# A change to a kernel

A Trainium2 kernel in Tile. Each change is traced through the code before it is run; then its result is given, and at the end why.

## The inputs

From the reference program:

~~~python
D_MODEL = 1024
BATCH = 1
SEQ = 2048
DEPTH = 1
DEC_BATCH = 8
DEC_SEQ = 16
PAST_LEN = 2048
CHUNK = 64
A_HEADS = 4
A_DK = 128
A_DV = 128
A_WIDTH = A_HEADS * A_DV
CONV_W = 4
B_HEADS = 8
B_DH = 64
B_WIDTH = B_HEADS * B_DH
BAND_CHUNKS = 8
BAND_PAST = BAND_CHUNKS * CHUNK
REL_MAX = 4 * CHUNK
REL_SIZE = REL_MAX + CHUNK
MIX_WIDTH = A_WIDTH + B_WIDTH
D_FF = 4 * D_MODEL
EPS = 1e-6
QA = 0
KA = QA + A_HEADS * A_DK
VA = KA + A_HEADS * A_DK
GA = VA + A_WIDTH
BA = GA + A_WIDTH
AA = BA + A_HEADS
QB = AA + A_HEADS
KB = QB + B_WIDTH
VB = KB + B_WIDTH
IN_COLS = VB + B_WIDTH
CONV_CH = GA - QA
kernel_name = "hybrid_gdn_chunkband_stream_step"
_drawn_inputs = setup_inputs
def setup_inputs(seed: int = 0) -> dict:
    key = jax.random.key(seed)
    ks = jax.random.split(key, 24)
    f32 = jnp.float32
    def nrm(k, shape, s):
        return jax.random.normal(k, shape, f32) * s
    band_len = min(BAND_PAST, PAST_LEN)
    dt = jnp.exp(jax.random.uniform(ks[16], (DEPTH, A_HEADS), f32, math.log(1e-3), math.log(1e-1)))
    return {
        "x_prompt": nrm(ks[0], (BATCH, SEQ, D_MODEL), 1.0),
        "x_sample": nrm(ks[1], (DEC_BATCH, DEC_SEQ, D_MODEL), 1.0),
        "state_conv": nrm(ks[2], (DEPTH, DEC_BATCH, CONV_W - 1, CONV_CH), 1.0),
        "state_gdn": nrm(ks[3], (DEPTH, DEC_BATCH, A_HEADS, A_DK, A_DV), 0.5),
        "cache_k_band": nrm(ks[4], (DEPTH, DEC_BATCH, band_len, B_HEADS, B_DH), 1.0),
        "cache_v_band": nrm(ks[5], (DEPTH, DEC_BATCH, band_len, B_HEADS, B_DH), 1.0),
        "c_prompt": nrm(ks[6], (BATCH, D_MODEL), 1.0),
        "c_sample": nrm(ks[7], (DEC_BATCH, D_MODEL), 1.0),
        "w_mod": nrm(ks[8], (DEPTH, D_MODEL, 6 * D_MODEL), D_MODEL ** -0.5),
        "b_mod": nrm(ks[9], (DEPTH, 6 * D_MODEL), 0.01),
        "norm1_g": 1.0 + nrm(ks[10], (DEPTH, D_MODEL), 0.1),
        "norm2_g": 1.0 + nrm(ks[11], (DEPTH, D_MODEL), 0.1),
        "w_in": nrm(ks[12], (DEPTH, D_MODEL, IN_COLS), D_MODEL ** -0.5),
        "conv_w": nrm(ks[13], (DEPTH, CONV_W, CONV_CH), CONV_W ** -0.5),
        "a_log": jnp.log(jax.random.uniform(ks[14], (DEPTH, A_HEADS), f32, 1.0, 16.0)),
        "dt_bias": dt + jnp.log(-jnp.expm1(-dt)),
        "gdn_norm_g": 1.0 + nrm(ks[15], (DEPTH, A_DV), 0.1),
        "qn_g": 1.0 + nrm(ks[17], (DEPTH, B_DH), 0.1),
        "kn_g": 1.0 + nrm(ks[18], (DEPTH, B_DH), 0.1),
        "rel_bias": nrm(ks[19], (DEPTH, B_HEADS, REL_SIZE), 0.5),
        "w_out": nrm(ks[20], (DEPTH, MIX_WIDTH, D_MODEL), MIX_WIDTH ** -0.5),
        "w_up": nrm(ks[21], (DEPTH, D_MODEL, D_FF), D_MODEL ** -0.5),
        "w_down": nrm(ks[22], (DEPTH, D_FF, D_MODEL), D_FF ** -0.5),
    }
def setup_inputs(seed=0):
    import zlib
    import numpy as np
    out = dict(_drawn_inputs(seed))
    spreads = {}
    factors = {'b_mod': 2.961, 'qn_g': 8.0, 'rel_bias': 3.622}
    for name, (base, spread) in spreads.items():
        noise = np.random.default_rng([zlib.crc32(name.encode()), seed]).standard_normal(out[name].shape)
        drawn = base * np.exp(spread * noise) if base else spread * noise
        out[name] = __import__('jax').numpy.asarray(drawn.astype(out[name].dtype))
    for name, factor in factors.items():
        out[name] = (out[name] * factor).astype(out[name].dtype)
    return out
~~~

## The kernel

This version passes the check below. Parts that the changes do not touch are left out, as marked.

~~~python
from contextlib import ExitStack
import concourse.bass as bass
import concourse.tile as tile
from concourse import mybir
from concourse.masks import make_identity
from concourse._compat import with_exitstack
F32 = mybir.dt.float32
F32R = mybir.dt.float32r
AF = mybir.ActivationFunctionType
ALU = mybir.AluOpType
AX = mybir.AxisListType.X
P = 128
D = 1024
KT = 8
SEQ = 2048
NTILE = 16
SMP = 16
NB = 8
SL = 16
AH = 4
BH = 8
DH = 64
FF = 4096
QB0 = 2056
GA0 = 1536
REL = 320
EXT = 768
# ... lines 28 to 39 stand in the diff
    return bass.AP(tensor=ap.tensor, offset=ap.offset, ap=dims)
def dram_ap(ap, offset, dims):
    return bass.AP(tensor=ap.tensor, offset=ap.offset + offset, ap=[list(d) for d in dims])
class Trunk:
    def __init__(self, ctx, tc, ins, outs):
        self.ctx, self.tc, self.nc = ctx, tc, tc.nc
        self.i, self.o = ins, outs
        nc = self.nc
        self.const = ctx.enter_context(tc.tile_pool(name="const", bufs=1))
        self.wp = ctx.enter_context(tc.tile_pool(name="wp", bufs=1))
        self.small = ctx.enter_context(tc.tile_pool(name="small", bufs=1))
        self.gp = ctx.enter_context(tc.tile_pool(name="psg", bufs=GP, space=bass.MemoryType.PSUM))
        d = lambda name, shape, dt=F32: nc.dram_tensor(name, shape, dt).ap()
        self.s_gate = d("s_gate", (2, 1 + NB, D))
        self.s_ext = d("s_ext", (BH, EXT))
        self.s_oa = d("s_oa", (NTILE + 1, P, 4, P))
        self.s_ob = d("s_ob", (NTILE + 1, P, 4, P))
        self.s_A = d("s_A", (len(BLOCKS1), 4, AH, 4, 32, 32))
        self.s_U = d("s_U", (len(BLOCKS1), 4, AH, 4, 32, 32))
        self.s_kt, self.s_vt, self.s_sg = (d(n, (NTILE + 1, P, AH * P)) for n in ("s_kt", "s_vt", "s_sg"))
        self.s_bias = d("s_bias", (BH, P, 640))
        self.s_bs = d("s_bs", (BH, SL, 528))
        self.s_kv = d("s_kv", (BH, P, NTILE, 2, P))
        self.s_q = d("s_q", (NTILE + 1, P, BH * DH))
        self.s_kn = d("s_kn", (P, BH * DH))
# ... lines 65 to 68 left out
    def tt(self, out, in0, in1, op, eng=None):
        (eng or self.nc.vector).tensor_tensor(out, in0, in1, op)
    def ts(self, out, in0, s1, op0, s2=None, op1=None, eng=None):
        e = eng or self.nc.vector
        if s2 is None:
            e.tensor_scalar(out, in0, s1, None, op0)
        else:
            e.tensor_scalar(out, in0, s1, s2, op0, op1)
    def act(self, out, in_, func, **kw):
        self.nc.scalar.activation(out, in_, func, **kw)
# ... lines 79 to 86 left out
    def split(self, hi, lo, src, lo_eng=None):
        self.nc.scalar.copy(hi, src)
        self.tt(lo, src, hi.bitcast(F32), ALU.subtract, eng=lo_eng)
    def later(self, fn, lag=1):
        self.deferred.append([lag, fn])
    def queue(self, gen, steps, key=None, lane=0):
        self.lanes[lane].append((key, gen))
# ... lines 94 to 97 left out
    def lane_step(self, lane):
        q = self.lanes[lane]
        while q:
# ... lines 101 to 103 left out
            q.pop(0)
        self.pending[lane] = 0
    def fill_step(self):
        for lane in (2, 1, 0):
            self.lane_step(lane)
    def drain_to(self, key):
        while any(k == key for q in self.lanes for k, _ in q):
            self.fill_step()
    def drain(self):
        while any(self.lanes):
            self.fill_step()
    def tick(self, cost=0):
        if any(self.lanes):
            self.fill_acc += cost * self.fill_rate
            while self.fill_acc >= 1.0:
                self.fill_acc -= 1.0
                self.fill_step()
# ... lines 121 to 129 left out
    def mm3(self, out, lh, ll, rh, rl, first, last):
        mm = self.nc.tensor.matmul
        mm(out, lh, rh, start=first, stop=False)
# ... lines 133 to 159 left out
    def constants(self):
        nc, c = self.nc, self.const
        self.ident = c.tile([P, P], F32, name="ident")
        make_identity(nc, self.ident)
        self.identr = c.tile([P, P], F32R, name="identr")
        nc.scalar.copy(self.identr, self.ident)
        self.sel = c.tile([P, 1 + NB], F32, name="sel")
        self.tt(self.sel, self.ident[:, 0:1 + NB], self.ident[:, 32:33 + NB], ALU.add)
        for g in (64, 96):
            self.tt(self.sel, self.sel, self.ident[:, g:g + 1 + NB], ALU.add)
# ... lines 170 to 174 left out
    def norm_rstd(self, ss, n, scale, name):
        t = self.small.tile([P, n], F32, tag="rstd", name=name, bufs=4)
        self.ts(t, ss, scale, ALU.mult, EPS, ALU.add)
        self.powr(t, t, -0.5)
        return t
    def modulation_start(self, first, tiles, p0):
        nc, i = self.nc, self.i
        R = 1 + NB
        self.modT = self.const.tile([P, 4, KT, R], F32, name="modT")
        self.cT = self.p1.tile([P, KT, 32], F32, name="cT")
# ... lines 185 to 194 stand in the diff
                nc.sync.dma_start(gains[8:16], i["norm2_g"][0].rearrange("(a b) -> a b", b=P))
                rows = p0.tile([P, 2, D], F32, name="rows")
                nc.gpsimd.memset(rows, 0.0)
                for k, sec in enumerate(dict.fromkeys(c[0] for c in first)):
                    nc.sync.dma_start(rows[0:R, k], dram_ap(i["b_mod"], sec * D, [[0, R], [1, D]]))
        th = p0.tile([P, D], F32, name="cth")[0:R]
        self.act(th, crow, AF.Tanh, scale=0.5)
        self.ts(crow, crow, 0.5, ALU.mult)
        self.stt(crow, th, 1.0, crow, ALU.add, ALU.mult)
        pt = self.pa.tile([P, 512], F32, tag="pa", name="pt")
        for k in range(KT):
            nc.tensor.transpose(pt[:, k * R:(k + 1) * R], crow[:, k * P:(k + 1) * P], self.ident[0:R, 0:R])
        nc.vector.memset(self.cT, 0.0)
        nc.vector.tensor_copy(self.cT[:, :, 0:R], pt[:, 0:KT * R].rearrange("p (k r) -> p k r", r=R))
        self.rowT = self.const.tile([P, 16], F32, name="rowT")
        pr = self.pa.tile([P, 512], F32, tag="pa", name="ptr")
# ... lines 211 to 232 stand in the diff
            rv = self.mod_load(*c, self.hp.tile([P, D], F32, tag="x", name="rawx", bufs=self.nx))
            self.later(lambda: self.mod_chunk(*c, rv), 2)
    def mod_load(self, sec, q, u, raw):
        c0 = sec * D + q * 256
        rv = raw.rearrange("p (a b) -> p a b", a=4)
        self.nc.sync.dma_start(rv, self.i["w_mod"][0][u * 512:(u + 1) * 512, c0:c0 + 256].rearrange("(k p) c -> p k c", p=P))
        return rv
    def mod_mm(self, ps, rv, u, first, last):
        for j in range(4):
            self.nc.tensor.matmul(ps[32 * j:32 * j + 32], self.cT[:, 4 * u + j], rv[:, j], start=first, stop=last)
    def mod_chunk(self, sec, q, u, rv):
        nc, i = self.nc, self.i
        R = 1 + NB
        if u == 0:
            self.mrow = self.cp.tile([P, 256], F32, tag="mrow", name="mrow", bufs=1)
            nc.gpsimd.memset(self.mrow, 0.0)
            nc.sync.dma_start(self.mrow[0:R], dram_ap(i["b_mod"], sec * D + q * 256, [[0, R], [1, 256]]))
        row = self.mrow
        ps = self.pa.tile([P, 512], F32, tag="pa", name="mps")[:, 0:256]
        self.mod_mm(ps, rv, u, True, True)
        self.tt(row, row, ps, ALU.add)
        if u:
            self.mod_finish(sec, q, row, self.pa, "pa")
    def mod_finish(self, sec, q, row, pool, tag):
        nc = self.nc
        R = 1 + NB
        kind, idx = (("sh", 0), ("sc", 1), ("g", 0), ("sh", 2), ("sc", 3), ("g", 1))[sec]
        pt = pool.tile([P, 512], F32, tag=tag, name="ptm")
        if kind == "g":
            nc.tensor.matmul(pt[0:R, 0:256], self.sel, row, start=True, stop=True)
            nc.vector.tensor_copy(row[0:R], pt[0:R, 0:256])
            nc.sync.dma_start(self.s_gate[idx, :, q * 256:(q + 1) * 256], row[0:R])
            return
        for j in range(2):
            nc.tensor.matmul(pt[:, j * R:(j + 1) * R], row[:, j * P:(j + 1) * P], self.sel, start=True, stop=True)
        pv = pt[:, 0:2 * R].rearrange("p (k r) -> p k r", r=R)
        m = self.modT[:, idx, 2 * q:2 * q + 2]
        if kind == "sc":
            g0 = (0 if idx == 1 else 8) + 2 * q
            self.stt(m, pv, 1.0, bcast(self.rowT[:, g0:g0 + 2], 2, R), ALU.add, ALU.mult)
        else:
            nc.vector.tensor_copy(m, pv)
    def x_src(self, t):
# ... lines 276 to 313 stand in the diff
            x = self.hp.tile([P, D], F32, tag="x", name="x", bufs=self.nx)
            nc.sync.dma_start(x, self.x_src(t))
        mv = self.small.tile([P, 2], F32, tag="bmv", name="bmv", bufs=2)
        if st is None:
            st = self.small.tile([P, 2, 6], F32, tag="bst", name="bst", bufs=NT2)
            for u in range(2):
                nc.vector.bn_stats(st[:, u], x[:, u * 512:(u + 1) * 512])
        nc.vector.bn_aggr(mv, st)
        ss = self.small.tile([P, 1], F32, tag="ss", name="ss", bufs=4)
        self.stt(ss, mv[:, 0:1], mv[:, 0:1], mv[:, 1:2], ALU.mult, ALU.add)
        r = self.norm_rstd(ss, 1, 1.0, "r")
        if self.inplace:
            self.act(x, x, AF.Copy, scale=r)
            return x
        xn = self.xnp.tile([P, D], F32, tag=self.xntag, name="xn", bufs=self.nxn)
        self.ts(xn, x, r, ALU.mult)
        return xn
    def phase1_consts(self):
# ... lines 332 to 338 left out
        def blockdiag(t):
            v = t.rearrange("p (b s) -> p b s", s=SL)
            sel(v, [[-SL, NB], [0, SL]], 0, 1)
            sel(v, [[SL, NB], [0, SL]], SL - 1, -1)
# ... lines 343 to 357 left out
        sel(bm, [[-SL, NB]], 0, 1)
        sel(bm, [[SL, NB]], SL - 1, -1)
        self.bm8 = bm
        self.gdng = c.tile([P, 1], F32, name="gdng")
        nc.sync.dma_start(self.gdng, dram_ap(i["gdn_norm_g"], 0, [[1, P], [1, 1]]))
        self.ts(self.gdng, self.gdng, 0.5, ALU.mult)
        self.qkg = c.tile([P, 2, DH], F32, name="qkg")
        nc.sync.dma_start(self.qkg[:, 0], dram_ap(i["qn_g"], 0, [[0, P], [1, DH]]))
        nc.sync.dma_start(self.qkg[:, 1], dram_ap(i["kn_g"], 0, [[0, P], [1, DH]]))
        self.ts(self.qkg[:, 0], self.qkg[:, 0], DH ** -0.5, ALU.mult)
        self.alog = c.tile([P, AH], F32, name="alog")
        self.dtb = c.tile([P, AH], F32, name="dtb")
        nc.sync.dma_start(self.alog, dram_ap(i["a_log"], 0, [[0, P], [1, AH]]))
# ... lines 371 to 394 stand in the diff
            w = self.cw[:, c, j:j + 1]
            if j == 0:
                self.act(y, src, AF.Copy, scale=w)
            else:
                self.stt(y, src, w, y, ALU.mult, ALU.add)
    def proj_a(self, tiles, hT, nxt=()):
        nc = self.nc
        n = len(tiles)
        T = n * P
        smp = SMP in tiles
# ... lines 405 to 410 left out
        def gates(half):
            xs = [] if half else [self.normed(None, t) for t in nxt]
            m = 256 + 8 * half
            ws = self.wslices("w_in", 0, GA0 + 256 * half, m, KT, 4)
            for j, tl in enumerate(tiles):
                tmps = self.load_a(nxt[j], xs[j], 0, 1) if j < len(xs) else None
                ps = self.gp.tile([P, 512], F32, tag="g", name="psg")
                for k in range(KT):
                    wh, wl = ws[k]
                    self.mm3(ps[:, 0:m], hT[:, k, 0, j * P:(j + 1) * P], hT[:, k, 1, j * P:(j + 1) * P], wh, wl,
# ... lines 421 to 423 left out
                self.act(th, ps[:, 0:256], AF.Tanh, scale=0.5)
# ... lines 425 to 429 left out
                if tmps:
                    self.load_b(j, tmps)
            for j in range(len(tiles), len(xs)):
                self.load_b(j, self.load_a(nxt[j], xs[j], 0, 1))
        gates(1)
        for h in range(AH):
            kq = self.bp.tile([P, 2, self.nt * P], F32, tag="kq", name="kq", bufs=8)
            blk["kq"].append(kq)
            for sec in (1, 0, 2):
                c = sec * 4 + h
                ws = self.wslices("w_in", 0, c * P, P, KT, KT)
                ps = self.gp.tile([P, 512], F32, tag="g", name="psq")
                pc = ps[:, 4:4 + T]
                for k in range(KT):
                    wh, wl = ws[k]
                    mm = nc.tensor.matmul
                    mm(pc, wh, hT[:, k, 0, 0:T], start=(k == 0), stop=False)
                    mm(pc, wh, hT[:, k, 1, 0:T], start=False, stop=False)
                    mm(pc, wl, hT[:, k, 0, 0:T], start=False, stop=(k == KT - 1))
                self.tick(24 * T)
                dst = kq[:, 1 - sec] if sec < 2 else self.cp.tile([P, self.nt * P], F32, tag="vT", name="vT", bufs=2)
# ... lines 451 to 455 left out
                if smp:
                    pres = self.cp.tile([P, NB, 3 + SL], F32, tag="pres", name="pres", bufs=2)
                    hs = self.hists[:, c].rearrange("p (b w) -> p b w", w=3)
                    pv = pc[:, Tp:T].rearrange("p (b s) -> p b s", s=SL)
                    nc.scalar.copy(pres[:, :, 0:3], hs)
                    nc.scalar.copy(pres[:, :, 3:], pv)
                    nc.scalar.copy(hs, pv[:, :, SL - 3:])
                    self.conv(y[:, Tp:T].rearrange("p (b s) -> p b s", s=SL), pres, c, P, sub=True)
# ... lines 464 to 472 left out
    def qkv_out(self, c, dst, tiles, ssq, ssk):
        nc = self.nc
        n, T, sec, h = len(tiles), len(tiles) * P, c // 4, c % 4
        pt = self.pa.tile([P, 512], F32, tag="pa", name="ptq")
        for j in range(n):
            nc.tensor.transpose(pt[:, j * P:(j + 1) * P], dst[:, j * P:(j + 1) * P], self.ident)
        if sec:
            st = self.cp.tile([P, self.nt * P], F32, tag="kvw", name="kvw", bufs=2)
            nc.scalar.copy(st[:, 0:T], pt[:, 0:T])
            dram = self.s_kt if sec == 1 else self.s_vt
            for j, tl in enumerate(tiles):
                nc.sync.dma_start(dram[tl][:, h * P:(h + 1) * P], st[:, j * P:(j + 1) * P])
        if sec == 2:
# ... lines 486 to 488 left out
        nc.vector.tensor_reduce((ssk if sec else ssq)[:, 0:n, h:h + 1],
# ... lines 490 to 493 left out
        S = [P, self.nt, AH]
# ... lines 495 to 511 left out
        self.act(u, u, AF.Exp, scale=-1.0)
# ... lines 513 to 531 left out
            ps = self.ps.tile([P, 512], F32, tag="ps", name="psd")
# ... lines 533 to 543 left out
    def tmp(self, tag, bufs=1):
        return self.tp.tile([P, 512], F32, tag=tag, name=tag, bufs=bufs)
    def psum(self, name):
        return self.ps.tile([P, 512], F32, tag="ps", name=name)
# ... lines 548 to 626 left out
        self.tt(g4(Ds), g4(E), bcast(strict, 1, AH), ALU.mult, eng=self.nc.gpsimd)
        self.tt(g4(E), g4(E), bcast(incl, 1, AH), ALU.mult)
        return E, Ds
    def gdn_pair(self, blk, j, E, Ds, bi):
        nc, g4 = self.nc, self.g4
        cs = slice(j * P, (j + 1) * P)
        A = g4(self.tmp("A", self.nA))
        for hp in range(2):
# ... lines 635 to 639 left out
            pv = pk.rearrange("p (u a i) -> p u a i", u=2, a=2)
# ... lines 641 to 648 left out
    def solve32(self, n, bi):
        nc = self.nc
        nb = 16 * n
        Z = self.hp.tile([P, D], F32, tag="big", name="Z", bufs=2).rearrange("p (j i) -> p j i", i=32)
# ... lines 653 to 657 left out
        T = self.tmp("Ds").rearrange("p (m i) -> p m i", m=16)
# ... lines 659 to 675 left out
    def gdn_inverse(self, tiles, A):
# ... lines 677 to 679 left out
        big = self.hp.tile([P, D], F32, tag="big", name="TW", bufs=2).rearrange("p (j h i) -> p j h i", j=4, h=AH)
        TW = {j: big[:, n] for n, j in enumerate(js)}
# ... lines 682 to 711 left out
    def gdn_c1(self, blk, j, X):
        g4, mm = self.g4, self.nc.tensor.matmul
        cs = slice(j * P, (j + 1) * P)
# ... lines 715 to 727 left out
        py = self.psum("pY")
# ... lines 729 to 770 left out
        self.act(oT, pt, AF.Copy, scale=self.gdng)
        nc.sync.dma_start(self.s_oa[tl], g4(oT))
    def gdn_sample(self, blk, j, U, ld, qk, prev):
# ... lines 774 to 776 left out
        cs = slice(j * P, (j + 1) * P)
# ... lines 778 to 783 left out
        for h in range(AH + 1):
# ... lines 785 to 790 left out
            if h < AH:
                nsb = self.sample_state(h + 1) if h + 1 < AH else None
                ps = self.psum("psS")
                pv = ps[:, 0:256].rearrange("p (b a s) -> p b a s", a=2, s=SL)
# ... lines 795 to 806 left out
        ps = self.psum("psg8")
# ... lines 808 to 812 left out
        for h in range(AH + 1):
# ... lines 814 to 820 left out
            if h < AH:
                wm = self.big()
                self.tt(wm, bcast(w2[:, h * P:(h + 1) * P], 1, NB), bcast(self.bm8, 2, P), ALU.mult)
                sb = self.sample_state(h)
                self.tt(sb, sb, bcast(eg[:, :, h], 2, P), ALU.mult, eng=nc.gpsimd)
# ... lines 826 to 828 left out
    def big(self):
        return self.hp.tile([P, D], F32, tag="big", name="big", bufs=2).rearrange("p (b v) -> p b v", v=P)
    def sample_state(self, h):
        sb = self.big()
        self.nc.sync.dma_start(sb, self.i["state_gdn"][0, :, h].rearrange("b k v -> k b v"))
        return sb
    def proj_b(self, tiles, hT, nxt=()):
        xs = []
        for sec in (1, 0, 2):
            if sec == 2:
                xs = [self.normed(None, t) for t in nxt]
            for half in range(2):
                ws = self.wslices("w_in", 0, QB0 + sec * 512 + half * 256, 256, KT, 4)
                last = sec == 2 and half
                for j, tl in enumerate(tiles):
                    tmps = self.load_a(nxt[j], xs[j], 0, 1) if last and j < len(nxt) else None
                    self.proj_b_tile(sec, half, tl, hT, j, ws)
                    if tmps:
                        self.load_b(j, tmps)
        for j in range(len(tiles), len(nxt)):
            self.load_b(j, self.load_a(nxt[j], xs[j], 0, 1))
        self.flush()
    def proj_b_tile(self, sec, half, tl, hT, j, ws):
        nc = self.nc
        H = BH // 2
        cs = slice(half * 256, (half + 1) * 256)
        hs = slice(half * H, (half + 1) * H)
        ps = self.gp.tile([P, 512], F32, tag="g", name="psb")[:, 0:256]
        for k in range(KT):
            wh, wl = ws[k]
            self.mm3(ps, hT[:, k, 0, j * P:(j + 1) * P], hT[:, k, 1, j * P:(j + 1) * P], wh, wl, k == 0, k == KT - 1)
        self.tick(24 * 256)
        raw = self.qp.tile([P, 256], F32, tag="qraw", name="qraw", bufs=3)
        rv = raw.rearrange("p (h d) -> p h d", d=DH)
        nc.scalar.copy(raw, ps)
        if sec < 2:
            sq = self.qp.tile([P, 256], F32, tag="sqb", name="sqb", bufs=1)
# ... lines 866 to 868 left out
            self.ts(ss, ss, 1.0 / DH, ALU.mult, EPS, ALU.add)
            self.powr(ss, ss, -0.5)
            self.tt(rv, rv, bcast(ss, 2, DH), ALU.mult)
            self.tt(rv, rv, bcast(self.qkg[:, sec], 1, H), ALU.mult)
        if sec == 0:
            nc.sync.dma_start(self.s_q[tl][:, cs], raw)
            return
        nm = "k" if sec == 1 else "v"
        if tl == SMP:
            nc.sync.dma_start(self.o[nm + "new_sample"][0].rearrange("b s h d -> (b s) (h d)")[:, cs], raw)
            if sec == 1:
                nc.sync.dma_start(self.s_kn[:, cs], raw)
            return
        if tl >= 12:
            nc.sync.dma_start(
                self.o[nm + "band_prompt"][0, 0, (tl - 12) * P:(tl - 11) * P].rearrange("s h d -> s (h d)")[:, cs], raw)
        st = self.qp.tile([P, H, 2, DH], F32R, tag="stk", name="stk", bufs=3)
        self.split(st[:, :, 0], st[:, :, 1], rv)
        if sec == 2:
# ... lines 888 to 890 left out
    def k_out(self, st, hs, tl):
        nc = self.nc
        H = BH // 2
        kT = self.qp.tile([P, H, P], F32R, tag="kTs", name="kTs", bufs=1)
        pt = self.pa.tile([P, 512], F32, tag=self.patag, name="ptk")
# ... lines 896 to 899 left out
    def conv_gen(self):
        nc = self.nc
        for src, w, dst in ((self.hist, 3, self.o["conv_prompt"][0].rearrange("b w c -> (b w) c")),
                            (self.hists, 24, self.o["conv_sample"][0].rearrange("b w c -> (b w) c"))):
            for g in range(3):
                ps = self.ps.tile([P, 512], F32, tag="ps", name="pcs")
                for u in range(4):
                    nc.tensor.transpose(ps[0:w, u * P:(u + 1) * P], src[:, g * 4 + u], self.ident)
# ... lines 908 to 911 left out
    def phase1(self):
        nc, tc = self.nc, self.tc
        with ExitStack() as st:
            P_ = lambda name, **kw: st.enter_context(tc.tile_pool(name=name, bufs=1, **kw))
            right = ExitStack()
            R_ = lambda name, bufs=1, **kw: right.enter_context(tc.tile_pool(name=name, bufs=bufs, side="right", **kw))
            self.p1, self.hp, self.qp = (P_(x) for x in ("p1c", "p1h", "p1q"))
            self.bp = R_("p1b")
            self.ps = R_("p1ps", 3, space=bass.MemoryType.PSUM)
            pst = ExitStack()
            self.pa = pst.enter_context(tc.tile_pool(name="p1pa", bufs=5 - GP, side="right", space=bass.MemoryType.PSUM))
            self.patag = "pa"
            self.nt = max(len(b) for b in BLOCKS1)
# ... lines 925 to 936 stand in the diff
            B = BLOCKS1
# ... lines 938 to 944 stand in the diff
                if bi == 1:
                    self.rel_bias()
                self.drain_to(bi - 2)
                blk = self.proj_a(tiles, self.hT, B[bi + 1] if bi in LATE else ())
                if bi == last:
                    break
                self.gdn(blk, tiles, bi)
                self.pace(0.95 * (cb(bi) * (bi not in LATE) + ca(bi + 1)), 6000)
                if bi not in LATE:
                    self.proj_b(tiles, self.hT, B[bi + 1])
            pst.close()
            self.pa = R_("p1pa2", 1, space=bass.MemoryType.PSUM)
            self.ap2 = R_("p1att", 1, space=bass.MemoryType.PSUM)
            self.ap = R_("p1at")
            self.queue(self.attention_first(BLOCKS2[0]), 1 + BH + BH // 2 * len(BLOCKS2[0]) + BH + 2, lane=2)
# ... lines 960 to 963 left out
            for b, nb in zip(rest, rest[1:] + [None]):
                self.proj_b(B[b], self.hT, B[nb] if nb is not None else ())
# ... lines 966 to 968 left out
        self.pa, self.patag = self.gp, "g"
        self.ap = self.ctx.enter_context(tc.tile_pool(name="p2a", bufs=1, side="right"))
        self.ap2 = self.ctx.enter_context(tc.tile_pool(name="p2att", bufs=1, space=bass.MemoryType.PSUM, side="right"))
    def rel_bias(self):
        nc = self.nc
        x = self.hp.tile([P, D], F32, tag="big", name="ext", bufs=2)
        ext, rev = x[0:BH, 0:REL], x[32:32 + BH, 0:EXT]
        nc.sync.dma_start(ext, self.i["rel_bias"][0])
        nc.vector.memset(rev[:, EXT - 64:], 0.0)
# ... lines 978 to 985 stand in the diff
        return s
    def softmax_to(self, s, ps, bias):
        nc = self.nc
        sv = s if len(ps.shape) == 2 else s.rearrange("p (z c) -> p z c", z=2)
        sm = self.small.tile([P, 4], F32, tag="sm", name="sm", bufs=4)
        nc.vector.tensor_tensor_reduce(sv, ps, bias, 1.0, NEG, ALU.add, ALU.max, sm[:, 0:1])
        self.ts(sm[:, 1:2], sm[:, 0:1], -1.0, ALU.mult)
        self.act(s, s, AF.Exp, bias=sm[:, 1:2], accum_out=sm[:, 2:3])
        nc.vector.reciprocal(sm[:, 3:4], sm[:, 2:3])
        self.ts(s, s, sm[:, 3:4], ALU.mult)
    def attention(self, tiles):
        m = len([t for t in tiles if t != SMP])
        return self.attention_gen(tiles), (BH + 1) * m + 4
    def attention_first(self, tiles):
# ... lines 1000 to 1003 left out
        W = n * P
# ... lines 1005 to 1008 left out
        def load(h):
            KV = ap.tile([P, n, 2, P], F32R, tag="KV", name="KV", bufs=2)
            bias = ap.tile([P, W], F32, tag="bias", name="bias", bufs=2)
            nc.gpsimd.dma_start(KV, self.s_kv[h, :, 0:n])
            nc.sync.dma_start(bias, self.s_bias[h, :, 640 - W:])
            nc.gpsimd.memset(bias[0:64, W - 64:], NEG)
            heads[h] = KV, bias
        def load_q(hp, j):
            q = ap.tile([P, 2, DH], F32, tag="q", name="q", bufs=2)
            nc.sync.dma_start(q, self.s_q[tiles[j]][:, hp * P:(hp + 1) * P].rearrange("p (h d) -> p h d", d=DH))
            qs = ap.tile([P, 2, 2, 2, DH], F32R, tag="qs", name="qs", bufs=1)
            self.split(qs[:, 0], qs[:, 1], bcast(q, 2, 2))
# ... lines 1021 to 1027 left out
            Q[hp, j] = Qt
        def scores(h):
            KV, bias = heads[h]
            ps = psum("psS")
            s = ap.tile([P, nk * P], F32, tag="S", name="sS", bufs=2)
# ... lines 1033 to 1035 left out
            for j in range(n):
                cs = slice(offs[j] * P, offs[j + 1] * P)
                self.softmax_to(s[:, cs], ps[:, cs], bias[:, W - (j + 1) * P:])
            return s
        def probs(h, s):
            pp = psum("psP")
            for a in range(nk):
                nc.tensor.transpose(pp[:, a * P:(a + 1) * P], s[:, a * P:(a + 1) * P], self.ident)
            PT = ap.tile([P, nk, 2, P], F32R, tag="PT", name="PT", bufs=1)
            self.split(PT[:, :, 0], PT[:, :, 1], pp[:, 0:nk * P].rearrange("p (a t) -> p a t", t=P))
            return PT
        def values(h, PT):
            KV = heads[h][0]
            pv = psum("pv").rearrange("p (z j t) -> p j z t", z=2, j=2)
            for j in range(n):
                for a in range(j + 1):
                    mm(pv[:, j], KV[:, a, 1], PT[:, offs[j] + a], start=(a == 0), stop=(a == j))
            pv = pv.rearrange("p j z t -> p z j t")
            tm = ap.tile([64, 2, n, P], F32, tag="otmp", name="otmp", bufs=1)
            nc.scalar.copy(tm, pv[64:128])
            self.tt(tm, tm, pv[0:64], ALU.add)
# ... lines 1057 to 1061 left out
        load(0)
        yield
        pr, PT = {}, {}
        for h in range(BH + 2):
            if h >= 2:
                values(h - 2, PT.pop(h - 2))
            if 1 <= h <= BH:
                PT[h - 1] = probs(h - 1, pr.pop(h - 1))
                yield
            if h < BH:
# ... lines 1072 to 1075 left out
                if h + 1 < BH:
                    load(h + 1)
                pr[h] = scores(h)
            yield
    def attention_gen(self, tiles):
        nc = self.nc
        mm = nc.tensor.matmul
        tiles = [t for t in tiles if t != SMP]
        n = len(tiles)
        k0 = max(0, tiles[0] - 4)
        W = tiles[-1] + 1 - k0
        ap, ap2 = self.ap, self.ap2
        heads, Q = {}, {}
        def psum(name):
            if name in ("pv", "pq"):
                return ap2.tile([P, 512], F32, tag="pv", name=name, bufs=4 - GP)
            return ap2.tile([P, 1024], F32, tag="att", name=name, bufs=2)
        def load_k(h):
            if h < BH:
                KV = ap.tile([P, 2080], F32R, tag="KV", name="KV", bufs=2)[:, 0:W * 2 * P].rearrange("p (t a c) -> p t a c", a=2, c=P)
                bias = ap.tile([P, 640], F32, tag="bias", name="bias", bufs=2)
                nc.gpsimd.dma_start(KV, self.s_kv[h, :, k0:k0 + W])
                nc.sync.dma_start(bias, self.s_bias[h])
                nc.gpsimd.memset(bias[0:64, 576:640], NEG)
                nc.gpsimd.memset(bias[64:P, 0:64], NEG)
                heads[h] = KV, bias
        def load_q(hp, t):
            q = ap.tile([P, 2, DH], F32, tag="q", name="q", bufs=2)
            nc.sync.dma_start(q, self.s_q[t][:, hp * P:(hp + 1) * P].rearrange("p (h d) -> p h d", d=DH))
            qs = ap.tile([P, 2, 2, 2, DH], F32R, tag="qs", name="qs", bufs=1)
            self.split(qs[:, 0], qs[:, 1], bcast(q, 2, 2))
            return qs
        def prep_q(hp, t, qs):
# ... lines 1109 to 1115 left out
            Q[hp, t] = Qt
# ... lines 1117 to 1119 left out
        def scores(h, t):
            m, w0 = span(t)
            KV, bias = heads[h]
# ... lines 1123 to 1129 left out
            return self.softmax(ap, ps[:, c0:c0 + m * P], bias[:, (5 - m) * P:640], m * P)
        def probs(h, t, pr):
            m, w0 = span(t)
            pp = psum("psP")
            for a in range(m):
                nc.tensor.transpose(pp[:, a * P:(a + 1) * P], pr[:, a * P:(a + 1) * P], self.ident)
            PT = ap.tile([P, 5, 2, P], F32R, tag="PT", name="PT", bufs=2)
            self.split(PT[:, 0:m, 0], PT[:, 0:m, 1], pp[:, 0:m * P].rearrange("p (a t) -> p a t", t=P))
            return PT
        def values(h, t, PT):
            m, w0 = span(t)
            KV = heads[h][0]
            pv = psum("pv")
            for a in range(m):
                mm(pv[:, 0:256].rearrange("p (z t) -> p z t", z=2), KV[:, w0 + a, 1], PT[:, a], start=(a == 0), stop=(a == m - 1))
            tm = ap.tile([64, 256], F32, tag="otmp", name="otmp", bufs=2)
            nc.scalar.copy(tm, pv[64:128, 0:256])
            self.tt(tm, tm, pv[0:64, 0:256], ALU.add)
            o = ap.tile([64, P], F32, tag="of", name="of", bufs=2)
# ... lines 1149 to 1153 left out
        todo = [(hp, t) for hp in range(4) for t in tiles]
        def next_q():
            hp, t = todo.pop(0)
            return hp, t, load_q(hp, t)
# ... lines 1158 to 1163 left out
        units = [(h, t) for h in range(BH) for t in tiles]
        pr, PT = {}, {}
        for i in range(len(units) + 3):
            if i >= 3:
                h, t = units[i - 3]
                values(h, t, PT.pop(i - 3))
                if t == tiles[-1]:
                    load_k(h + 2)
            if 2 <= i < len(units) + 2:
                PT[i - 2] = probs(*units[i - 2], pr.pop(i - 2))
# ... lines 1174 to 1179 left out
            yield
    def sample_gen(self):
        nc, i = self.nc, self.i
        mm = nc.tensor.matmul
        gt = lambda nm: self.fp.tile([P, D], F32, tag="gate", name=nm, bufs=2).rearrange("p (a q t) -> p a q t", a=2, q=4)
        qk, qb = gt("qk"), gt("qb")
        QT, KnT = qk[:, 0], qk[:, 1]
        bias = self.ap.tile([P, 640], F32, tag="bias", name="bias_s", bufs=2)[:, 0:528]
# ... lines 1188 to 1194 stand in the diff
        hm = self.sp.tile([P, BH], F32, name="hm", bufs=1)
        nc.gpsimd.memset(hm, 1.0)
        for base, cm, st in ((0, 1, -SL), (SL - 1, -1, SL)):
            nc.gpsimd.affine_select(hm, hm, pattern=[[st, BH]], compare_op=ALU.is_ge, fill=0.0, base=base, channel_multiplier=cm)
        hu = self.sp.tile([P, 2], F32, name="hu", bufs=1)
        nc.vector.tensor_reduce(hu.unsqueeze(2), hm.rearrange("p (a u) -> p u a", u=2), AX, ALU.add)
        yield
        for nat, dst in zip(nats, (QT, KnT)):
            pt = self.gp.tile([P, 512], F32, tag="g", name="psn")
            for p in range(4):
                nc.tensor.transpose(pt[:, p * P:(p + 1) * P], nat[:, p * P:(p + 1) * P], self.ident)
            nc.scalar.copy(dst, pt.rearrange("p (a t) -> p a t", t=P))
        oT = self.sp.tile([P, 4, P], F32, name="oTs", bufs=1)
        yield
        for b in range(NB):
# ... lines 1210 to 1213 left out
            for t in range(4):
                if t == 2:
                    yield
                kn = self.sp.tile([P, 4, P], F32, tag="kn", name="kn", bufs=2)
                nc.sync.dma_start(kn, i["cache_k_band"][0, b, t * P:(t + 1) * P].rearrange("p (a u) d -> p a (u d)", u=2))
                kns.append(kn)
                if t % 2:
                    yield
                    pt = self.ap2.tile([P, 1024], F32, tag="att", name="psk", bufs=2)
                    for w in range(2):
                        for p in range(4):
                            nc.tensor.transpose(pt[:, (4 * w + p) * P:(4 * w + p + 1) * P], kns[t - 1 + w][:, p], self.ident)
                    pv = pt.rearrange("p (w a t) -> p w a t", w=2, a=4)
                    for a in range(2):
                        nc.scalar.copy(KTs[a][:, :, (t - 1) * P:(t + 1) * P].rearrange("p a (w t) -> p w a t", w=2),
                                       pv[:, :, 2 * a:2 * a + 2])
            for a in range(2):
                nc.sync.dma_start(vns[a], i["cache_v_band"][0, b, a * 256:(a + 1) * 256].rearrange("(t p) h d -> p t (h d)", p=P))
                nc.vector.tensor_copy(KTs[a][:, :, 512:528], KnT[:, 2 * a:2 * a + 2, b * SL:(b + 1) * SL])
            vw = self.hp.tile([P, 4, P], F32, tag="htmp", name="vw", bufs=2).rearrange("p a b -> p (a b)")[0:SL]
            nc.sync.dma_start(vw, self.o["vnew_sample"][0, b].rearrange("s h d -> s (h d)"))
            Q = qb[:, b % 2].rearrange("p a t -> p (a t)")
            for u in range(2):
                q0 = Q[u * 64:(u + 1) * 64, 0:1]
                dst = bass.AP(tensor=q0.tensor, offset=q0.offset + u * SL, ap=[list(q0.ap[0]), [2 * SL, 4], [1, SL]])
                nc.vector.tensor_copy(dst, QT[u * 64:(u + 1) * 64, :, b * SL:(b + 1) * SL])
            yield
            ps = self.ap2.tile([P, 1024], F32, tag="att", name="psSs", bufs=2).rearrange("p (z c) -> p z c", z=2)[:, :, 0:264]
            for z in range(2):
                for p in range(4):
                    rs = slice(2 * SL * p, 2 * SL * (p + 1))
                    mm(ps[rs, z], Q[:, rs], KTs[p // 2][:, p % 2, z * 264:(z + 1) * 264], start=True, stop=True)
            pr = self.softmax(self.ap, ps, bias.rearrange("p (z c) -> p z c", z=2), 528)
            yield
            pp = self.ap2.tile([P, 1024], F32, tag="att", name="psPs", bufs=2)
            for t in range(4):
                nc.tensor.transpose(pp[:, t * P:(t + 1) * P], pr[:, t * P:(t + 1) * P], self.ident)
            nc.tensor.transpose(pp[0:SL, 512:640], pr[:, 512:528], self.ident)
            PT = self.ap.tile([P, 5, 2, P], F32R, tag="PT", name="PTs", bufs=2).bitcast(F32).rearrange("p a b t -> p (a b t)")
            nc.scalar.copy(PT[:, 0:512], pp[:, 0:512])
            nc.vector.tensor_copy(PT[0:SL, 512:640], pp[0:SL, 512:640])
            yield
            po = self.ap2.tile([P, 512], F32, tag="pv", name="psos", bufs=4 - GP)
            for t in range(5):
                for p in range(4):
                    rs, cs = slice(2 * SL * p, 2 * SL * (p + 1)), slice(p * P, (p + 1) * P)
                    pt = PT[:, t * P + rs.start:t * P + rs.stop] if t < 4 else PT[0:SL, 512 + rs.start:512 + rs.stop]
                    mm(po[rs, 0:P], pt, vns[t // 2][:, t % 2, cs] if t < 4 else vw[:, cs], start=(t == 0), stop=(t == 4))
            on = self.ap.tile([P, DH], F32, tag="on", name="on", bufs=1)
            self.ts(on, po[:, DH:P], hu[:, 1:2], ALU.mult)
            self.stt(on, po[:, 0:DH], hu[:, 0:1], on, ALU.mult, ALU.add)
            yield
            pt = self.ap2.tile([P, 512], F32, tag="pv", name="psot", bufs=4 - GP)[0:64, 0:P]
            nc.tensor.transpose(pt, on, self.ident)
            pov = pt.rearrange("p (a u s) -> p a u s", u=2, s=SL)
            for u in range(2):
                nc.vector.tensor_copy(oT[u * 64:(u + 1) * 64, :, b * SL:(b + 1) * SL], pov[:, :, u])
            yield
        nc.sync.dma_start(self.s_ob[SMP], oT)
    def gate_tile(self, idx, smp):
        nc = self.nc
        g = self.fp.tile([P, D], F32, tag="gate", name="gate", bufs=2)
        if smp:
            nc.sync.dma_start(g, dram_ap(self.s_gate, (idx * (1 + NB) + 1) * D, [[D, NB], [0, SL], [1, D]]))
        else:
            nc.sync.dma_start(g, dram_ap(self.s_gate, idx * (1 + NB) * D, [[0, P], [1, D]]))
        return g
    def out_proj(self, tiles, gates):
        nc = self.nc
        x1 = []
        for j, t in enumerate(tiles):
            cs = slice(j * P, (j + 1) * P)
            for q, src in enumerate((self.s_oa, self.s_ob)):
                f = self.hp.tile([P, 4, P], F32, tag="htmp", name="of", bufs=2)
                nc.sync.dma_start(f, src[t])
                ks = slice(4 * q, 4 * q + 4)
                self.split(self.hT[:, ks, 0, cs], self.hT[:, ks, 1, cs], f)
        sts = [self.small.tile([P, 2, 6], F32, tag="bst", name="ost", bufs=NT2) for _ in tiles]
        for group in ((0,), (1,), (2, 3)):
            wq = [self.wslices("w_out", 0, q * 256, 256, KT, 4) for q in group]
            for j, t in enumerate(tiles):
                if group[0] == 0:
                    x = self.fp.tile([P, D], F32, tag="x1", name="x1", bufs=self.nt)
                    nc.sync.dma_start(x, self.x_src(t))
                    x1.append(x)
                cs = slice(j * P, (j + 1) * P)
# ... lines 1300 to 1309 left out
                if group[-1] == 3:
                    xn = self.normed(x1[j], t, sts[j])
# ... lines 1312 to 1321 left out
        ps = self.gp.tile([P, 512], F32, tag="g", name="psu")
# ... lines 1323 to 1338 left out
    def ffn(self, tiles, h2, x1):
        nc = self.nc
        n = len(tiles)
        T = n * P
# ... lines 1343 to 1373 left out
    def phase2(self):
        nc, tc = self.nc, self.tc
        with ExitStack() as st:
# ... lines 1377 to 1380 left out
            self.hT = self.p2.tile([P, KT, 2, self.nt * P], F32R, name="hT2")
# ... lines 1382 to 1429 left out
~~~

## The check

Each version is built for the chip and then run in the instruction-level simulator with its race detector on. The run must end, and the outputs must be finite and agree with the reference within bounds. A version can fail by a data race, a semaphore race, a deadlock, NaN or inf, wrong values, a read of memory that it has not written, or a refusal by the build. The simulator fills memory that was never written with NaN and refuses most reads of bytes that still belong to an earlier tile. Tile gives a tile its slot at its first write; tiles of one tag take their slots in the order in which the code first writes them, while other ready work may be reordered; a deadlock over slots is found when the kernel is built. The race detector takes semaphore waits and drains, with what follows from them, as order. Queue order serves between TensorE's matmuls and transposes, except in the row-tile case below; on another engine it does not order a compute instruction's write after an earlier compute instruction's read, whatever the distance. It also counts as data races, when nothing orders them, two engines on one PSUM bank and 32-partition quadrant, reads included; two matmuls from different row tiles of one tiling mode into one bank and quadrant; and two Pool instructions in which different Q7 cores both read or both write the same 16 partitions, the cores being counted from each operand's start partition. A wait on an engine's compute instruction covers its earlier compute instructions. Most reads of SBUF or PSUM bytes last written under another tensor's name are refused, padding included.

## Change 1, to the kernel above

~~~diff
--- before.py
+++ after.py
@@ -28,12 +28,12 @@
 EPS = 1e-6
 NEG = -1.0e30
 BLOCKS1 = [[0, 1, SMP], [2, 3, 4], [5, 6, 7], [8, 9, 10], [11, 12, 13], [14, 15]]
-BLOCKS2 = [[0, 1], [2, 3, 4, 5], [6, 7, 8, 9], [10, 11, 12, 13], [14, 15, SMP]]
+BLOCKS2 = [[0, 1], [2, 3, 4], [5, 6, 7, 8], [9, 10, 11, 12], [13, 14, 15, SMP]]
 NGRP = 4
 NT2 = max(len(b) for b in BLOCKS2)
 LATE = (4, 2)
 GP = 3
-NPRE = 9
+NPRE = 12
 def bcast(ap, axis, n):
     dims = [list(x) for x in ap.ap]
     dims.insert(axis, [0, n])
@@ -185,10 +185,16 @@
         crow = p0.tile([P, D], F32, name="crow")[0:R]
         nc.sync.dma_start(crow[0:1], i["c_prompt"])
         nc.sync.dma_start(crow[1:R], i["c_sample"])
-        load = lambda n: self.mod_load(*first[n], p0.tile([P, D], F32, tag="raw0", name="raw0", bufs=NPRE))
         rvs, xs = [], []
-        for n in range(min(NPRE, len(first))):
-            rvs.append(load(n))
+        def load(n):
+            pool, tag, bufs = (self.hp, "big", 2) if n in (NPRE, NPRE + 1) else (p0, "raw0", NPRE)
+            rvs.append(self.mod_load(*first[n], pool.tile([P, D], F32, tag=tag, name="raw0", bufs=bufs)))
+        for n in range(min(NPRE + 2, len(first))):
+            load(n)
+            if n % 4 == 3 and len(xs) < len(tiles):
+                x = self.hp.tile([P, D], F32, tag="x", name="x", bufs=self.nx)
+                nc.sync.dma_start(x, self.x_src(tiles[len(xs)]))
+                xs.append(x)
             if n == 1:
                 gains = p0.tile([16, P], F32, name="gains")
                 nc.sync.dma_start(gains[0:8], i["norm1_g"][0].rearrange("(a b) -> a b", b=P))
@@ -211,22 +217,27 @@
         nc.tensor.transpose(pr[:, 0:16], gains, self.ident[0:16, 0:16])
         nc.vector.tensor_copy(self.rowT, pr[:, 0:16])
         order = list(dict.fromkeys(c[0] for c in first))
+        xs = [self.normed(x, t) for x, t in zip(xs, tiles)]
+        done = []
+        def finish():
+            sec, q, row = done.pop(0)
+            self.mod_finish(sec, q, row, self.gp, "g")
+            if sec == first[-1][0] and q % 2:
+                for j, t in enumerate(tiles):
+                    self.load_bq(j, q // 2, self.load_aq(t, xs[j], 0, 1, q // 2))
         for n, (sec, q, u) in enumerate(first):
-            if n + NPRE < len(first):
-                rvs.append(load(n + NPRE))
-            if n % 4 == 3 and len(xs) < len(tiles):
-                x = self.hp.tile([P, D], F32, tag="x", name="x", bufs=self.nx)
-                nc.sync.dma_start(x, self.x_src(tiles[len(xs)]))
-                xs.append(x)
             if u == 0:
                 ps = self.gp.tile([P, 512], F32, tag="g", name="mps")[:, 0:256]
             self.mod_mm(ps, rvs[n], u, u == 0, u == 1)
+            if n + NPRE + 2 < len(first):
+                load(n + NPRE + 2)
             if u:
                 row = rows[:, order.index(sec), q * 256:(q + 1) * 256]
                 self.tt(row, row, ps, ALU.add)
-                self.mod_finish(sec, q, row, self.gp, "g")
-        self.conv_consts(p0)
-        return xs
+                done.append((sec, q, row))
+                if len(done) > 1:
+                    finish()
+        finish()
     def mod_step(self):
         if self.mod_todo:
             c = self.mod_todo.pop(0)
@@ -276,38 +287,33 @@
         if t == SMP:
             return self.i["x_sample"].rearrange("b s d -> (b s) d")
         return self.i["x_prompt"][0, t * P:(t + 1) * P, :]
-    def load_hT(self, tiles, xs, sh, sc):
-        for j, t in enumerate(tiles):
-            xn = self.normed(xs[j] if xs else None, t)
-            self.load_b(j, self.load_a(t, xn, sh, sc))
-            self.fill_step()
     def load_a(self, t, xn, sh, sc):
-        nc = self.nc
-        tmps = []
-        for q in range(2):
-            ks = slice(4 * q, 4 * q + 4)
-            ps = self.pa.tile([P, 512], F32, tag=self.patag, name="psh").rearrange("p (k t) -> p k t", t=P)
+        return [self.load_aq(t, xn, sh, sc, q) for q in range(2)]
+    def load_aq(self, t, xn, sh, sc, q):
+        nc = self.nc
+        ks = slice(4 * q, 4 * q + 4)
+        ps = self.pa.tile([P, 512], F32, tag=self.patag, name="psh").rearrange("p (k t) -> p k t", t=P)
+        for k in range(4):
+            nc.tensor.transpose(ps[:, k], xn[:, (4 * q + k) * P:(4 * q + k + 1) * P], self.ident)
+        tmp = self.hp.tile([P, 4, P], F32, tag="htmp", name="htmp", bufs=2)
+        if t == SMP:
+            f = lambda a: a.rearrange("p k (b s) -> p k b s", s=SL)
+            self.tt(f(tmp), f(ps), bcast(self.modT[:, sc, ks, 1:], 3, SL), ALU.mult)
+            self.tt(f(tmp), f(tmp), bcast(self.modT[:, sh, ks, 1:], 3, SL), ALU.add)
+        else:
             for k in range(4):
-                nc.tensor.transpose(ps[:, k], xn[:, (4 * q + k) * P:(4 * q + k + 1) * P], self.ident)
-            tmp = self.hp.tile([P, 4, P], F32, tag="htmp", name="htmp", bufs=2)
-            tmps.append(tmp)
-            if t == SMP:
-                f = lambda a: a.rearrange("p k (b s) -> p k b s", s=SL)
-                self.tt(f(tmp), f(ps), bcast(self.modT[:, sc, ks, 1:], 3, SL), ALU.mult)
-                self.tt(f(tmp), f(tmp), bcast(self.modT[:, sh, ks, 1:], 3, SL), ALU.add)
-            else:
-                for k in range(4):
-                    a, b = self.modT[:, sc, 4 * q + k, 0:1], self.modT[:, sh, 4 * q + k, 0:1]
-                    if k % 2:
-                        self.act(tmp[:, k], ps[:, k], AF.Identity, scale=a, bias=b)
-                    else:
-                        self.ts(tmp[:, k], ps[:, k], a, ALU.mult, b, ALU.add)
-        return tmps
+                a, b = self.modT[:, sc, 4 * q + k, 0:1], self.modT[:, sh, 4 * q + k, 0:1]
+                if k % 2:
+                    self.act(tmp[:, k], ps[:, k], AF.Identity, scale=a, bias=b)
+                else:
+                    self.ts(tmp[:, k], ps[:, k], a, ALU.mult, b, ALU.add)
+        return tmp
     def load_b(self, j, tmps):
-        cs = slice(j * P, (j + 1) * P)
         for q, tmp in enumerate(tmps):
-            ks = slice(4 * q, 4 * q + 4)
-            self.split(self.hT[:, ks, 0, cs], self.hT[:, ks, 1, cs], tmp)
+            self.load_bq(j, q, tmp)
+    def load_bq(self, j, q, tmp):
+        cs, ks = slice(j * P, (j + 1) * P), slice(4 * q, 4 * q + 4)
+        self.split(self.hT[:, ks, 0, cs], self.hT[:, ks, 1, cs], tmp)
     def normed(self, x, t, st=None):
         nc = self.nc
         if x is None:
@@ -371,24 +377,24 @@
         nc.sync.dma_start(self.dtb, dram_ap(i["dt_bias"], 0, [[0, P], [1, AH]]))
         self.act(self.alog, self.alog, AF.Exp)
         self.ts(self.alog, self.alog, -1.0, ALU.mult)
-    def conv_consts(self, p0):
+    def conv_consts(self):
         nc, c, i = self.nc, self.p1, self.i
         self.cw = c.tile([P, 12, 4], F32, name="cw")
         self.hist = c.tile([P, 12, 3], F32, name="hist")
         nc.vector.memset(self.hist, 0.0)
         self.hists = c.tile([P, 12, NB * 3], F32, name="hists")
-        for g in range(3):
-            gs = slice(g * 512, (g + 1) * 512)
-            t = p0.tile([24, D], F32, tag="cwt", name="cwt", bufs=3)
-            w4, h24 = t[0:4, 0:512], t[0:24, 512:1024]
+        for g in range(6):
+            gs = slice(g * 256, (g + 1) * 256)
+            t = self.qp.tile([P, 256], F32, tag="qraw", name="cwt", bufs=3)
+            w4, h24 = t[32:36], t[0:24]
             nc.sync.dma_start(w4, i["conv_w"][0][:, gs])
             nc.sync.dma_start(h24, i["state_conv"][0].rearrange("b w c -> (b w) c")[:, gs])
             ps = self.pa.tile([P, 512], F32, tag="pa", name="psc")
-            for k in range(4):
-                nc.tensor.transpose(ps[:, k * 4:(k + 1) * 4], w4[:, k * P:(k + 1) * P], self.ident[0:4, 0:4])
+            for k in range(2):
+                nc.tensor.transpose(ps[:, k * 4:(k + 1) * 4], w4[:, k * P:(k + 1) * P], self.ident[32:36, 32:36])
                 nc.tensor.transpose(ps[:, 64 + k * 24:64 + (k + 1) * 24], h24[:, k * P:(k + 1) * P], self.ident[0:24, 0:24])
-            self.ts(self.cw[:, 4 * g:4 * g + 4], ps[:, 0:16].rearrange("p (k r) -> p k r", r=4), 0.5, ALU.mult)
-            nc.vector.tensor_copy(self.hists[:, 4 * g:4 * g + 4], ps[:, 64:160].rearrange("p (k r) -> p k r", r=24))
+            self.ts(self.cw[:, 2 * g:2 * g + 2], ps[:, 0:8].rearrange("p (k r) -> p k r", r=4), 0.5, ALU.mult)
+            nc.vector.tensor_copy(self.hists[:, 2 * g:2 * g + 2], ps[:, 64:112].rearrange("p (k r) -> p k r", r=24))
     def conv(self, y, pre, c, n, sub=None):
         for j in range(4):
             src = pre[:, j:j + n] if sub is None else pre[:, :, j:j + SL]
@@ -925,12 +931,13 @@
             self.nx, self.nA, self.inplace = 3, 4, True
             self.hT = self.p1.tile([P, KT, 2, self.nt * P], F32R, name="hT1")
             with tc.tile_pool(name="p0", bufs=1, side="right") as p0:
-                xs = self.modulation_start([(sec, q, u) for q in range(4) for sec in (1, 0) for u in range(2)],
-                                           BLOCKS1[0], p0)
+                self.modulation_start([(sec, q, u) for q in range(4) for sec in (1, 0) for u in range(2)],
+                                      BLOCKS1[0], p0)
             self.mod_todo = [(sec, q, u) for sec in (2, 3, 4, 5) for q in range(4) for u in range(2)]
             self.tp = R_("p1t")
             self.cp = pst.enter_context(tc.tile_pool(name="p1a", bufs=1, side="right"))
             self.phase1_consts()
+            self.conv_consts()
             S0 = self.tp.tile([P, AH, P], F32, tag="S", name="S", bufs=1)
             nc.vector.memset(S0, 0.0)
             self.S = S0
@@ -938,7 +945,6 @@
             ca = lambda b: 24 * (512 + 1536) * len(B[b])
             cb = lambda b: 24 * 1536 * len(B[b])
             last = len(B) - 1
-            self.load_hT(B[0], xs, 0, 1)
             for bi, tiles in enumerate(B):
                 self.bi = bi
                 self.keep["w_in"] = bi == 0
@@ -978,8 +984,8 @@
         nc.vector.tensor_copy(rev[:, EXT - 64 - REL:EXT - 64], ext[:, ::-1])
         nc.vector.tensor_copy(rev[:, 0:EXT - 64 - REL], bcast(ext[:, REL - 1], 1, EXT - 64 - REL))
         nc.sync.dma_start(self.s_ext, rev)
-        nc.sync.dma_start(self.s_bias, dram_ap(self.s_ext, P, [[EXT, BH], [-1, P], [1, 640]]))
-        nc.sync.dma_start(self.s_bs, dram_ap(self.s_ext, P, [[EXT, BH], [-1, SL], [1, 528]]))
+        nc.gpsimd.dma_start(self.s_bias, dram_ap(self.s_ext, P, [[EXT, BH], [-1, P], [1, 640]]))
+        nc.gpsimd.dma_start(self.s_bs, dram_ap(self.s_ext, P, [[EXT, BH], [-1, SL], [1, 528]]))
     def softmax(self, ap, ps, bias, n):
         s = ap.tile([P, 640], F32, tag="S", name="sS", bufs=3)[:, 0:n]
         self.softmax_to(s, ps, bias)
@@ -1188,7 +1194,7 @@
         nc.sync.dma_start(bias, self.s_bs.rearrange("h s c -> (h s) c"))
         nats = []
         for src in (self.s_q[SMP], self.s_kn):
-            nat = self.sp.tile([P, 512], F32, tag="kn", name="nat", bufs=2)
+            nat = self.hp.tile([P, 4, P], F32, tag="htmp", name="nat", bufs=2).rearrange("p a b -> p (a b)")
             nc.sync.dma_start(nat, src)
             nats.append(nat)
         nc.vector.memset(qb, 0.0)
~~~

### Trace

1. Hunks in order.
- `BLOCKS2` is recut, with block sizes 2, 3, 4, 4, 4; `NT2` stays 4. `NPRE` goes from 9 to 12.
- `load(n)`: tag `raw0` in `p0` (bufs 12); loads 12 and 13 go to tag `big` in `hp` (bufs 2). The `x` loads move into the preload loop.
- `normed` runs before the matmul loop. `finish()` delays `mod_finish` and calls `load_aq`/`load_bq` (tags `g`, `pa`, `htmp`; `hT`, `modT`).
- `load_hT` is removed; `load_a` and `load_b` are split per half.
- `conv_consts` uses tag `qraw` in six groups, with `w4` at partitions 32 to 35.
- `phase1` calls `conv_consts()` after `phase1_consts()` and drops `load_hT`.
- The `s_bias` and `s_bs` DMAs move to GpSimd.
- `nat` moves to tag `htmp` in `hp`.

2. Slots for the weight chunks. `first` has 16 entries, in the order (1,0,0), (1,0,1), (0,0,0), (0,0,1), (1,1,0) and so on to (0,3,1). The preload runs `range(min(14, 16))`. Chunks 0 to 11 take the 12 `raw0` slots; chunks 12 and 13 take both `big` slots. Does a load wait on a slot that cannot free? `if n + NPRE + 2 < len(first)` holds for n = 0 and 1 only, which gives `load(14)` and `load(15)` on `raw0`. Each stands after the `mod_mm` that reads chunk 0 or 1, so a slot frees. `rvs` is appended in order 0 to 15, so `rvs[n]` matches `first[n]`. The `big` tiles are read at n = 12 and 13, before the later `big` tiles of `rel_bias` and `gdn` are written.

3. The `x` tiles. `n % 4 == 3` hits n = 3, 7 and 11: three tiles for `[0, 1, SMP]`, with `self.nx` = 3. `inplace` is True, so `normed` returns `x` itself and takes no fourth slot. It needs `bmv` (bufs 2), `bst` (4), `ss` (4) and `rstd` (4), each released inside its own call. `normed` reads no `modT`, so the early call has all its inputs.

4. The delayed finish, run by hand. At n = 1, `done` = [(1,0)] and nothing finishes. n = 3 finishes (1,0); n = 5 (0,0); n = 7 (1,1); n = 9 (0,1); n = 11 (1,2); n = 13 (0,2); n = 15 (1,3). The trailing `finish()` takes (0,3). All eight finish and `done` ends empty. `first[-1][0]` is 0, so the loads fire at (0,1) with half 0 and at (0,3) with half 1.

Does `load_aq` read `modT` columns not yet written? `mod_finish` writes `modT[:, idx, 2*q:2*q+2]`. Half 0 reads k = 0 to 3 of indices 0 and 1, written by (1,0), (0,0), (1,1), (0,1), all finished by n = 9. Half 1 reads k = 4 to 7, written by (1,2), (0,2), (1,3), (0,3), the last in the same call just above. `rowT` is written before the loop. `self.patag` and `self.hT` are set in `phase1` before `modulation_start`.

5. PSUM tag `g`, bufs 3. At n = 3 the tile `mps` is consumed by `self.tt(row, row, ps, ALU.add)` before `finish()` takes `ptm`. At most one `mps` and one `ptm` are live. Each `mps` starts with `start=first` per quadrant, and the `ptm` groups are single matmuls. Tag `pa` has 5 − 3 = 2 bufs; each `psh` is read into `tmp` in the same call. In `load_aq`, ScalarE and VectorE alternate on one `psh` bank, and Tile serializes same-bank pairs of two engines within a tensor. Each `htmp` is consumed by `load_bq` before the next-but-one is written. The removed `load_hT` also held `fill_step()`; the printed `queue` calls and `gdn` come later, so the lanes had no printed work there.

6. `conv_consts` addressing. g runs 0 to 5 over 6 × 256 = 1536 columns, and `cw[:, 2g:2g+2]` covers channels 0 to 11. Group 0 writes `ps[:, 0:8]` and `ps[:, 64:112]`, exactly the ranges read. The DMAs write `t[32:36]` and `t[0:24]` over all 256 columns, and only those partitions are read. `ident[32:36, 32:36]` is an identity block that starts on the same partition as `w4`. The shape `[P, 256]` and bufs 3 agree with the later `qraw` tile. The call precedes `proj_a`, the first reader of `cw` and `hists`.

7. The TensorE neighbours in `conv_consts`. The order is `w4` k = 0, `h24` k = 0, `w4` k = 1, `h24` k = 1. The Trainium skill, "TensorE: Matmul & The Clock Gate", states that a transpose is a matmul and that the row of its tile position follows the operands' start partition in SBUF. `w4` has 4 partitions from 32, so it sits in the row tile at 32. `h24` has 24 partitions from 0, so it sits in the row tile at 0. Both fit a 32-row tile and both write 128 output partitions, so the tiling mode is the same. Before the change both operands started at partition 0.

All four write the single tile `psc`, 512 fp32 columns, one 2 KiB bank: columns 0 to 7 and 64 to 111, on all four quadrants. Does anything order the `w4` transpose and the `h24` transpose? Their bytes are disjoint and neither reads what the other writes, so no data edge exists. Tile gives two TensorE instructions queue order only, which does not serve across row tiles. The `h24` transpose waits on its DMA, not on the earlier transpose. The Trainium skill, "PSUM — Partial Sum Buffer", states that different row tiles may not reach one bank together, that software must separate them, and that such writes raise the collision error. The check counts this pair as a data race. It occurs in group 0 and in every group after.

8. The bias DMAs. Both are fp32 to fp32, DRAM to DRAM, with no cast or transpose, which is legal from GpSimd. `s_bias` has 8 × 128 = 1024 runs of 640 elements. The lowest offset is 128 − 127 = 1 and the highest in a row is 128 + 639 = 767, inside 768. Tile's dependency tracking orders them after the `s_ext` write across queues. Whether 1024 runs fit the descriptor carveout, the Trainium skill does not say.

9. `nat` on `htmp`, bufs 2. Both slots are held across one `yield` until the transposes. A third `htmp` write in that window by `out_proj` would wait on those transposes. The interleaving lines of `phase2` are left out.

10. `BLOCKS2`. The tiles cover 0 to 15 and `SMP` once each. For [5,6,7,8], k0 = 1 and W = 8, so 8 × 256 = 2048 ≤ 2080. For [13,14,15], k0 = 9 and W = 7. For [2,3,4], k0 = 0 and W = 5. All fit.

11. Space. `p0` gains three `raw0` slots of 4 KiB and loses three `cwt` slots of 4 KiB, a net of zero. `big` and `htmp` are existing tags of `hp`.

12. Weighing. Steps 2 to 6, 8, 10 and 11 show no fault. Step 9 leaves a slot deadlock possible but unshown. Step 7 is a fault on every schedule, early in phase 1: transposes from row tiles 32 and 0 write one bank of `psc` with no wait between them. The version is expected to fail as a data race.

Verdict before the run: it fails with a data race (chance of passing: 12 in 100).

### Result

The version failed with a data race.

~~~text
PsumBankConflict: PSUM bank conflict (core 0): PE WRITE(psc_445) and the earlier PE WRITE(psc_445) both use PSUM bank 3, partitions 0-31, and nothing orders them: the earlier instruction is PE instruction #135 and engine PE is only synchronized with PE instructions through #109. PSUM collision: two Tensor Engine matmuls from different row tiles (stationary operands at SBUF partitions 32 and 0, tiling mode 32x128) write the same PSUM bank quadrant (partitions 0-127 and 0-127) without ordering. The PE array runs different row tiles of one tiling mode concurrently; on trn2 this is NRT error 1004 (PSUM_COLLISION) at 4 or more fp32 columns per matmul and silently wrong sums at 1-2 columns.
Prior Instruction I-446 :  PE Matmult wait:S[Activation_49]>=21 out=[dt.float32@psc_445_set:[[512, 128], [1, 4]]] in=[dt.float32@ident_67_set+4128:[[128, 4], [1, 4]], dt.float32@cwt_442_set+8192:[[256, 4], [1, 128]]] start_tensor_calc=True stop_tensor_calc=True is_transpose=True tile_size=(32, 128) tile_position=(32, 0) 
Current Instruction I-447 :  PE Matmult wait:S[DMAHW7_49]>=64 out=[dt.float32@psc_445_set+64:[[512, 128], [1, 24]]] in=[dt.float32@ident_67_set:[[128, 24], [1, 24]], dt.float32@cwt_442_set:[[256, 24], [1, 128]]] start_tensor_calc=True stop_tensor_calc=True is_transpose=True tile_size=(32, 128) tile_position=(0, 0) 
~~~

## Trying a fix

Step 7 found this: I-446 (`w4`, `ident` +4128, tile position (32, 0)) and I-447 (`h24`, position (0, 0)) both write bank 3, `psc_445`; PE is synchronized only through #109, before #135. Packing `w4` behind `h24` at 24 to 28 leaves one row tile, without another bank.

~~~diff
--- before.py
+++ after.py
@@ -387,13 +387,13 @@
             gs = slice(g * 256, (g + 1) * 256)
             t = self.qp.tile([P, 256], F32, tag="qraw", name="cwt", bufs=3)
-            w4, h24 = t[32:36], t[0:24]
+            w4, h24 = t[24:28], t[0:24]
             nc.sync.dma_start(w4, i["conv_w"][0][:, gs])
             nc.sync.dma_start(h24, i["state_conv"][0].rearrange("b w c -> (b w) c")[:, gs])
             ps = self.pa.tile([P, 512], F32, tag="pa", name="psc")
             for k in range(2):
-                nc.tensor.transpose(ps[:, k * 4:(k + 1) * 4], w4[:, k * P:(k + 1) * P], self.ident[32:36, 32:36])
-                nc.tensor.transpose(ps[:, 64 + k * 24:64 + (k + 1) * 24], h24[:, k * P:(k + 1) * P], self.ident[0:24, 0:24])
-            self.ts(self.cw[:, 2 * g:2 * g + 2], ps[:, 0:8].rearrange("p (k r) -> p k r", r=4), 0.5, ALU.mult)
-            nc.vector.tensor_copy(self.hists[:, 2 * g:2 * g + 2], ps[:, 64:112].rearrange("p (k r) -> p k r", r=24))
+                nc.tensor.transpose(ps[:, k * 28:(k + 1) * 28], t[0:28, k * P:(k + 1) * P], self.ident[0:28, 0:28])
+            pv = ps[:, 0:56].rearrange("p (k r) -> p k r", r=28)
+            self.ts(self.cw[:, 2 * g:2 * g + 2], pv[:, :, 24:28], 0.5, ALU.mult)
+            nc.vector.tensor_copy(self.hists[:, 2 * g:2 * g + 2], pv[:, :, 0:24])
     def conv(self, y, pre, c, n, sub=None):
         for j in range(4):
~~~

Each group now makes two transposes of 28 partitions from partition 0, so queue order serves between them. The two DMAs write all 28 rows read; 56 columns fit the bank, with history in columns 0 to 23 and weights in 24 to 27 of each part. SBUF and PSUM totals stay unchanged. The main remaining risk is a fault the race hid, chiefly the two `nat` tiles holding both `htmp` slots across a yield; it looks less likely than a pass. Chance of passing: 77 in 100.

The patched version passed the check.

The run confirms that one transpose operand of 28 partitions from partition 0 passes the check; the patched version was not run on a chip. It cures the fault: the second row tile is gone from `conv_consts`. It adds no wait between transposes, though each one now reads the bytes of both DMAs. It gives up only the start of `w4` at partition 32 and its separate transposes; the rest of change 1 stays. The feared slot deadlock over `nat` did not arise. The other hunks passed together, and no run tested one alone.

## Why change 1 failed

The rule comes from the message and from the PSUM page that step 7 names: different row tiles may not access one bank together, and software must separate them. The two agree.

The original kernel also wrote both transposes into one `psc`, but `t[0:4, 0:512]` and `t[0:24, 512:1024]` both started at partition 0. That is one row tile, where queue order serves.

A chip would be harmed if the two overlap: with 4 and 24 columns, that page gives error 1004 (not run on a chip).

The trace in hindsight. The verdict was right. Step 7 decided it: it named the pair of operands, the shared bank and the missing wait.

Step 5 leaned on left-out lines for the empty lanes behind the removed `fill_step()`. Step 9 left the interleaving in `phase2` open, and step 8 left the descriptor carveout open, though the SBUF and DMA pages give its 16 KiB per partition and the 16 bytes of a descriptor. The patched version keeps the delayed `finish()`, `nat` on `htmp` and both GpSimd DMAs, so no slot deadlock arises and the build and simulator accept them. The carveout question stays open for the chip (not run).

To carry over. When a change moves a matmul or transpose operand to another start partition, list the other TensorE writes into the same PSUM bank and compare their operands' row tiles. Writes from different row tiles of one tiling mode into one bank and quadrant need a wait or an explicit drain between them: queue order does not serve there, even when their columns are disjoint.
